# A change to a kernel

A Trainium2 kernel in raw Bass. Each change is traced through the code before it is run; then its result is given, and at the end why.

## The inputs

From the reference program:

~~~python
D_MODEL = 2048
BATCH = 1
SEQ = 256
DEPTH = 1
DEC_BATCH = 8
DEC_SEQ = 4
PAST_LEN = 2048
PAGE_SIZE = 128
N_META = 16
D_ATTN = D_MODEL // 2
N_HEADS = 8
HEAD_DIM = D_ATTN // (2 * N_HEADS)
D_CONV = D_MODEL - D_ATTN
CONV_W = 31
D_FF = 4 * D_MODEL
D_IN = 3 * D_ATTN + 2 * D_CONV
Q_BLOCK = 128
EPS = 1e-6
NEG_INF = -1e30
kernel_name = "hymba_diffattn_conformer_step"
_drawn_inputs = setup_inputs
def setup_inputs(seed: int = 0) -> dict:
    key = jax.random.key(seed)
    ks = jax.random.split(key, 24)
    f32 = jnp.float32
    n_pages = PAST_LEN // PAGE_SIZE
    n_used = DEC_BATCH * n_pages
    n_phys = n_used + max(1, n_used // 4)
    nrm = lambda k, s, sc: jax.random.normal(k, s, f32) * sc
    page_table = jax.random.permutation(ks[5], n_phys)[:n_used].reshape(DEC_BATCH, n_pages).astype(jnp.int32)
    return {
        "x_prompt": nrm(ks[0], (BATCH, SEQ, D_MODEL), 1.0),
        "x_sample": nrm(ks[1], (DEC_BATCH, DEC_SEQ, D_MODEL), 1.0),
        "cache_k": nrm(ks[2], (DEPTH, n_phys, PAGE_SIZE, 2 * N_HEADS, HEAD_DIM), 1.0),
        "cache_v": nrm(ks[3], (DEPTH, n_phys, PAGE_SIZE, N_HEADS, 2 * HEAD_DIM), 1.0),
        "state_conv": nrm(ks[4], (DEPTH, DEC_BATCH, CONV_W - 1, D_CONV), 0.5),
        "page_table": page_table,
        "meta_tokens": nrm(ks[6], (N_META, D_MODEL), 1.0),
        "attn_norm": 1.0 + nrm(ks[7], (DEPTH, D_MODEL), 0.02),
        "w_in": nrm(ks[8], (DEPTH, D_MODEL, D_IN), D_MODEL ** -0.5),
        "q_norm": 1.0 + nrm(ks[9], (DEPTH, HEAD_DIM), 0.02),
        "k_norm": 1.0 + nrm(ks[10], (DEPTH, HEAD_DIM), 0.02),
        "lambda_q1": nrm(ks[11], (DEPTH, HEAD_DIM), 0.1),
        "lambda_k1": nrm(ks[12], (DEPTH, HEAD_DIM), 0.1),
        "lambda_q2": nrm(ks[13], (DEPTH, HEAD_DIM), 0.1),
        "lambda_k2": nrm(ks[14], (DEPTH, HEAD_DIM), 0.1),
        "attn_subln": 1.0 + nrm(ks[15], (DEPTH, 2 * HEAD_DIM), 0.02),
        "dw_w": nrm(ks[16], (DEPTH, CONV_W, D_CONV), CONV_W ** -0.5),
        "dw_b": nrm(ks[17], (DEPTH, D_CONV), 0.02),
        "conv_ln_g": 1.0 + nrm(ks[18], (DEPTH, D_CONV), 0.02),
        "conv_ln_b": nrm(ks[19], (DEPTH, D_CONV), 0.02),
        "w_out": nrm(ks[20], (DEPTH, D_ATTN + D_CONV, D_MODEL), (D_ATTN + D_CONV) ** -0.5),
        "mlp_norm": 1.0 + nrm(ks[21], (DEPTH, D_MODEL), 0.02),
        "w_up": nrm(ks[22], (DEPTH, D_MODEL, D_FF), D_MODEL ** -0.5),
        "w_down": nrm(ks[23], (DEPTH, D_FF, D_MODEL), D_FF ** -0.5),
    }
def setup_inputs(seed=0):
    import zlib
    import numpy as np
    out = dict(_drawn_inputs(seed))
    spreads = {}
    factors = {'q_norm': 4.788,
     'lambda_k2': 3.01,
     'attn_subln': 5.583,
     'dw_b': 3.783,
     'conv_ln_g': 6.409,
     'conv_ln_b': 7.408,
     'mlp_norm': 3.364}
    for name, (base, spread) in spreads.items():
        noise = np.random.default_rng([zlib.crc32(name.encode()), seed]).standard_normal(out[name].shape)
        drawn = base * np.exp(spread * noise) if base else spread * noise
        out[name] = __import__('jax').numpy.asarray(drawn.astype(out[name].dtype))
    for name, factor in factors.items():
        out[name] = (out[name] * factor).astype(out[name].dtype)
    return out
~~~

## The kernel

This version passes the check below. Parts that the changes do not touch are left out, as marked.

~~~python
from contextlib import ExitStack
import concourse.bass as bass
import concourse.mybir as mybir
F32 = mybir.dt.float32
F32R = mybir.dt.float32r
I32 = mybir.dt.int32
ALU = mybir.AluOpType
ACT = mybir.ActivationFunctionType
AX = mybir.AxisListType.X
ds = bass.ds
P = 128
EPS = 1e-6
NEG_INF = -1e30
LAMBDA_INIT = 0.2
N_META = 16
SEQ = 256
N_SEQ = 8
DEC = 4
N_SMP = N_SEQ * DEC
T_P = N_META + SEQ
T = T_P + N_SMP
T_OUT = T - N_META
# ... lines 23 to 28 left out
TAPS = 31
D_FF = 8192
D_IN = 3 * D_ATTN + 2 * D_CONV
N_PAGES = 16
VC = 512
MT = VC // P
CK = 2
NC = KT // CK
RAW = 4
SPL = 2
KR = 4
# ... lines 40 to 44 left out
PAST = N_PAGES * P
SG = 4
NG = N_PAGES // SG
# ... lines 48 to 52 left out
HB = 4
ATT_S = PAIR_V
CONV_S = 4
# ... lines 56 to 70 left out
NAT = [(0, 128), (128, 128), (256, 16), (T_P, N_SMP)]
def build_step(nc, x_prompt, x_sample, cache_k, cache_v, state_conv, page_table, meta_tokens,
# ... lines 73 to 76 left out
    with ctx:
        def sb(name, shape, dt=F32):
            return ctx.enter_context(nc.sbuf_tensor(name, shape, dt))
# ... lines 80 to 86 left out
        def sem(name):
            return ctx.enter_context(nc.semaphore(name))
        ident = sb("ident", [P, P])
        ones = sb("ones", [P, P])
        new_mask = sb("new_mask", [N_SMP, N_SEQ, DEC])
# ... lines 92 to 99 left out
        pages_sb = sb("pages_sb", [1, N_SEQ * N_PAGES], I32)
# ... lines 101 to 109 left out
        (v_nat, k_nat, prob, probT, causal), (a_hi, a_lo) = aliased(
            [("v_nat", [P, 4, D_ATTN], F32), ("k_nat", [P, 4, D_ATTN], F32), ("prob", [P, 2, T_P], F32),
# ... lines 112 to 116 left out
        (x_nat, st_nat), (y_nat, y_smp), (page,) = aliased(
            [("x_nat", [P, 3, D], F32), ("st_nat", [120, 2, D_CONV], F32)],
            [("y_nat", [P, 2, D], F32), ("y_smp", [N_SMP, D], F32)],
# ... lines 120 to 124 left out
        pT = sb("pT", [P, N_PAGES, SC])
        s_rows = sb("s_rows", [SC, PAST + N_SMP])
# ... lines 127 to 133 left out
        s_cur = sb("s_cur", [N_SMP, SC])
        o_rows = sb("o_rows", [SC, 4 * P])
        s_new = sb("s_new", [N_SMP, N_SEQ, N_H, QC])
# ... lines 137 to 144 left out
        v_st = flat_tmp[:, 2 * SEQ:2 * SEQ + 3 * P].rearrange("p (i d) -> p i d", d=P)
        sq_st = flat_tmp[:, 7 * P:9 * P]
        acc = ctx.enter_context(nc.psum_tensor("acc", [P, MT, 512], F32))
# ... lines 148 to 167 left out
        acc_free = sem("acc_free")
# ... lines 169 to 183 left out
        exp_ok = sem("exp_ok")
        sel_v = sem("sel_v")
        pt_mm = sem("pt_mm")
        pt_a = sem("pt_a")
        pt_d = sem("pt_d")
        an_mm = sem("an_mm")
        sn_t = sem("sn_t")
        sn_a = sem("sn_a")
        an_ok = sem("an_ok")
        pv_mm = sem("pv_mm")
        or_ok = sem("or_ok")
        ex_mm = sem("ex_mm")
        o_ok = sem("o_ok")
        gate_e = sem("gate_e")
# ... lines 198 to 208 stand in the diff
        pa_exp = sem("pa_exp")
        pa_v = sem("pa_v")
        pa_t = sem("pa_t")
        pa_tc = sem("pa_tc")
        pa_o = sem("pa_o")
        pa_oc = sem("pa_oc")
        nw_m = sem("nw_m")
        nw_v = sem("nw_v")
        sub_sq = sem("sub_sq")
        sub_mm = sem("sub_mm")
        sub_rt = sem("sub_rt")
        sub_v = sem("sub_v")
        cv_p = sem("cv_p")
        cv_s = sem("cv_s")
# ... lines 223 to 249 left out
        def w_chunk(w, row, col):
            return w[ds(row, CK * P), ds(col, VC)].rearrange("(k p) n -> p k n", p=P)
        block = ctx.enter_context(nc.Block())
        @block.sync
        def _(sp):
# ... lines 255 to 259 left out
            def load_page(s, j, keys, wait=None):
                r = sp.value_load(pages_sb[0:1, ds(N_PAGES * s + j, 1)], min_val=0, max_val=n_phys - 1)
                src = k_pages if keys else v_pages
                slot = j % KR + (0 if keys else KR)
                if wait:
                    sp.wait_ge(*wait)
                sp.dma_start(page[:, slot], src[ds(r, 1)].rearrange("a p n -> p (a n)"))\
                  .then_inc(page_in[slot], 16)
            xp = x_prompt[0]
            sp.dma_start(x_nat[0:N_META, 0, :], meta_tokens).then_inc(x_in[0], 16)
            sp.dma_start(x_nat[N_META:P, 0, :], xp[0:P - N_META, :]).then_inc(x_in[0], 16)
            sp.dma_start(x_nat[:, 1, :], xp[P - N_META:2 * P - N_META, :]).then_inc(x_in[1], 16)
            sp.dma_start(x_nat[0:16, 2, :], xp[2 * P - N_META:SEQ, :]).then_inc(x_in[2], 16)
# ... lines 273 to 286 left out
            def body(ks, vs, n, nxt=None, first=False):
                for j in range(N_PAGES + 2):
                    if ks is not None and j < N_PAGES:
                        load_page(ks, j, True, None if first and j < KR else (kT_mm[1], N_PAGES * ks + j - KR + 1))
                    if vs is not None and j >= 2:
                        i = j - 2
                        load_page(vs, i, False, (pv_mm, KR + N_PAGES * vs + i - KR + 1))
                    if n is not None and j % 2 == 1 and j < N_PAGES:
# ... lines 295 to 337 left out
        def _(pool):
            def row(v):
                return v.rearrange("(a n) -> a n", n=P)
            pool.dma_start(vec_nat[V_ATTN:V_ATTN + 16, :], row(attn_norm[0])).then_inc(small_in, 16)
            pool.dma_start(vec_nat[V_MLP:V_MLP + 16, :], row(mlp_norm[0])).then_inc(small_in, 16)
            pool.dma_start(vec_nat[V_DWB:V_DWB + 8, :], row(dw_b[0])).then_inc(small_in, 16)
            pool.dma_start(vec_nat[V_LNG:V_LNG + 8, :], row(conv_ln_g[0])).then_inc(small_in, 16)
            pool.dma_start(vec_nat[V_LNB:V_LNB + 8, :], row(conv_ln_b[0])).then_inc(small_in, 16)
            pool.dma_start(vec_nat[V_SUB:V_SUB + 1, :], attn_subln).then_inc(small_in, 16)
            for half in range(2):
                pool.dma_start(vec_nat[V_Q:V_Q + 1, HD * half:HD * (half + 1)], q_norm).then_inc(small_in, 16)
                pool.dma_start(vec_nat[V_K:V_K + 1, HD * half:HD * (half + 1)], k_norm).then_inc(small_in, 16)
# ... lines 350 to 355 left out
            pool.affine_select(out=ident[:], in_=ident[:], compare_op=ALU.not_equal, fill=1.0, base=0,
                               pattern=[[-1, P]], channel_multiplier=1).then_inc(consts, 1)
            pool.affine_select(out=new_mask[:], in_=new_mask[:], compare_op=ALU.is_ge, fill=NEG_INF, base=0,
# ... lines 359 to 364 left out
            pool.affine_select(out=new_mask[:], in_=new_mask[:], compare_op=ALU.is_ge, fill=NEG_INF, base=0,
# ... lines 366 to 369 left out
            pool.affine_select(out=pick[:], in_=pick[:], compare_op=ALU.not_equal, fill=1.0, base=0,
                               pattern=[[-DEC, 2], [-QC, N_H], [-1, DEC]], channel_multiplier=1).then_inc(consts, 1)
            for b in range(2):
                for s in range(4):
                    pool.dma_start(st_nat[30 * s:30 * (s + 1), b, :], st[4 * b + s]).then_inc(state_in, 16)
            pool.dma_start(cw_nat[:, :], dw_w[0]).then_inc(state_in, 16)
            pool.dma_start(pages_sb[0:1, :], page_table.rearrange("s (a n) -> a (s n)", a=1)).then_inc(pages_in, 16)
            for i, v in enumerate((lambda_q1, lambda_q2, lambda_k1, lambda_k2)):
                pool.dma_start(lam_in[0:1, i, :], v).then_inc(state_in, 16)
            kp = k_prompt[0, 0].rearrange("t h d -> t (h d)")
            vp = v_prompt[0, 0].rearrange("t h d -> t (h d)")
            ks = k_sample[0].rearrange("b t h d -> (b t) (h d)")
            vs = v_sample[0].rearrange("b t h d -> (b t) (h d)")
            for s in range(N_SEQ):
# ... lines 384 to 391 stand in the diff
            pool.wait_ge(acc_ok, MT * Q_V)
            pool.memset(causal[:], 0.0).then_inc(causal_ok, 1)
            pool.wait_ge(causal_ok, 1)
            pool.affine_select(out=causal[:], in_=causal[:], compare_op=ALU.is_ge, fill=NEG_INF, base=0,
# ... lines 396 to 403 stand in the diff
                    .then_inc(kc_out, 16)
            pool.wait_ge(gate_v, 24)
            pool.wait_ge(set_v, 9)
            pool.tensor_copy(ext[:, :, :, TAPS - 1:], z[:, 24:32, PAD + T_P:ZW].rearrange("p c (s t) -> p c s t", t=DEC))\
                .then_inc(cv_s, 1)
            full = [P, 8, N_SEQ, DEC]
            bias = vec[:, V_DWB:V_DWB + 8].unsqueeze(2).unsqueeze(3).to_broadcast(full)
            pool.wait_ge(nat_mm, 8)
            pool.tensor_copy(c_smp, bias).then_inc(cv_s, 1)
            for j in range(TAPS):
                tap = taps[:, :, j:j + 1].unsqueeze(3).to_broadcast(full)
                pool.wait_ge(cv_s, 2 + 2 * j)
                pool.tensor_tensor(c_prod[:], ext[:, :, :, j:j + DEC], tap, ALU.mult).then_inc(cv_s, 1)
# ... lines 417 to 419 left out
        def _(pe):
# ... lines 421 to 424 left out
            def products(n, kt, hi, lo, c0, width, tile=None):
                slot = kt // CK % SPL
                if kt % CK == 0:
                    pe.wait_ge(lo_ok, RAW + NC * n + kt // CK + 1)
                for m in range(MT):
                    if kt == 0:
                        pe.wait_ge(acc_free, MT * n + m + 1)
                    wh = w_hi[:, slot, kt % CK, P * m:P * (m + 1)]
                    wl = w_lo[:, slot, kt % CK, P * m:P * (m + 1)]
                    t = kt if tile is None else tile
                    ah, al = hi[:, t, c0:c0 + width], lo[:, t, c0:c0 + width]
                    out = acc[:, m, 0:width]
# ... lines 437 to 441 left out
                    elif kt % CK == CK - 1 and m == MT - 1:
# ... lines 443 to 448 left out
            for kt in range(KT):
                if kt >= 4:
                    pe.wait_ge(x_kept, kt - 3)
                for t, (t0, n) in enumerate(TOK):
                    last = transpose(acc[:, kt % 4, t0:t0 + n], x_nat[0:n, t, P * kt:P * (kt + 1)],
# ... lines 454 to 456 left out
            for kt in range(KT):
# ... lines 458 to 473 left out
                if kt == 8:
                    pe.wait_ge(set_v, 14)
                    for t, (t0, n) in enumerate(TOK):
# ... lines 477 to 487 left out
            for h in range(N_H):
                for i in range(2):
                    rows = slice(HD * i, HD * (i + 1))
                    last = mm(aux[0:N_SMP, i, 0:N_SEQ * N_H * DEC].rearrange("p (s h t) -> p s h t", h=N_H, t=DEC)[:, :, h, :],
                              z[rows, 8 + h, PAD + T_P:PAD + T],
                              z[rows, h, PAD + T_P:PAD + T].rearrange("p (s t) -> p s t", t=DEC), start=True, stop=True)
# ... lines 494 to 498 left out
            def turn_keys(s, j):
                pe.wait_ge(page_in[j % KR], 16 * (NG * s + j // KR + 1))
                for half in range(2):
                    pe.wait_ge(kT_ok[half], N_PAGES * s + j + 1)
                    for h in range(4):
                        last = transpose(aux[:, half, P * h:P * (h + 1)],
                                         page[:, j % KR, P * (4 * half + h):P * (4 * half + h + 1)], ident[:])
                    last.then_inc(kT_mm[half], 1)
            def score(s, j):
                pe.wait_ge(kT_ok[0], 1 + N_PAGES * s + j + 1)
                pe.wait_ge(kT_ok[1], 1 + N_PAGES * s + j + 1)
# ... lines 510 to 517 left out
            def turn_probs(s, half):
                if half == 0:
# ... lines 520 to 522 left out
                for g in (2 * half, 2 * half + 1):
# ... lines 524 to 529 left out
            def new_keys(vs, ks):
                if vs is not None:
# ... lines 532 to 535 left out
                    mm(aux[0:N_SMP, 3, SC:SC + N_H * DEC], s_rows[:, PAST:PAST + N_SMP],
                       pick_s[:].rearrange("p a c t -> p (a c t)"), start=True, stop=True).then_inc(an_mm, 1)
                if ks is not None:
                    pe.wait_ge(qc_ok, 3 * (ks + 1))
                    pe.sem_inc(pe_go, 1)
                    transpose(aux[0:SC, 3, 0:N_SMP], s_cur[:], ident[0:N_SMP, 0:N_SMP]).then_inc(sn_t, 1)
            def values(s, j, keys):
# ... lines 543 to 547 left out
                for half in range(2):
                    rows = slice(SC // 2 * half, SC // 2 * (half + 1))
                    last = mm(aux[rows, 3, :], pT[:, j, rows], page[:, KR + j % KR, 512 * half:512 * (half + 1)],
                              start=(j == 0), stop=(j == N_PAGES - 1))
                last.then_inc(pv_mm, 1)
            def body(ks, vs, n, middle=None, end=None, finish=None):
                for j in range(N_PAGES):
# ... lines 555 to 570 left out
                if middle:
                    middle(N_PAGES)
                if ks is not None:
                    score(ks, N_PAGES - 1)
                if vs is not None:
                    values(vs, N_PAGES - 2, ks is not None)
                    values(vs, N_PAGES - 1, ks is not None)
                    if finish:
                        finish()
                    pe.wait_ge(or_ok, vs + 1)
                    for c in range(4):
                        last = mm(aux[:, 3, 0:N_H * DEC].rearrange("p (a c t) -> p a c t", a=2, c=4)[:, :, c, :],
                                  o_rows[:, P * c:P * (c + 1)], pick_s[:, :, c, :], start=True, stop=True)
                    last.then_inc(ex_mm, 1)
            body(0, None, ATT_FIRST)
            with pe.Fori(0, PAIR_V) as s:
                body(s + 1, s, s + ATT_FIRST + 1)
            pe.wait_ge(acc_free, MT * (Q_V + 1))
            b = 0
            for base, parts in ((16, NAT), (8, NAT), (24, ((T_P - 32, 32), (T_P, N_SMP)))):
                if base == 24:
                    pe.wait_ge(gate_v, 24)
# ... lines 593 to 610 stand in the diff
                    for k0, k1 in ((0, nk - P), (nk - P, nk)):
                        mm(acc[:, i, k0:k1], q_st[:, i, P * blk:P * (blk + 1)],
                           z[:, ds(8 + h, 1), PAD + k0:PAD + k1].rearrange("p a t -> p (a t)"),
                           start=True, stop=(k0 == 0))
                    mm(acc[:, i, nk - P:nk], ident[:], causal[:], start=False, stop=True).then_inc(pa_s, 1)
            def key_tiles(blk):
                return [(0, P), (P, P), (2 * P, N_META)] if blk else [(0, P), (P, N_META)]
            def p_turn(u, blk):
                pe.wait_ge(pa_v, 4 * (u + 1))
                pe.wait_ge(pa_tc, 1 + 2 * u)
                for i, (k0, n) in enumerate(key_tiles(blk)):
                    last = transpose(acc[0:n, 2, P * i:P * (i + 1)], prob[:, 0, k0:k0 + n], ident[:])
                last.then_inc(pa_t, 1)
# ... lines 624 to 629 stand in the diff
                    last = mm(acc[:, 3, 0:P], v_st[0:n, i, :], probT[0:n, i, :],
                              start=(i == 0), stop=(i == len(tiles) - 1))
                last.then_inc(pa_o, 1)
            def sub_sum(h):
                pe.wait_ge(sub_sq, h + 1)
# ... lines 635 to 652 stand in the diff
                if j == 3:
                    pe.wait_ge(cv_s, CV_S)
                    pe.wait_ge(cv_p, 8 * TAPS)
                    pe.wait_ge(pa_exp, 1 + 4 * N_H)
                    for c in range(8):
                        last = mm(acc[:, 0, 0:T_OUT], ones[:], z[:, 16 + c, 0:T_OUT], start=(c == 0), stop=(c == 7))
                    last.then_inc(ln_mm, 1)
                if j in (6, 7):
                    for c in range(4 * (j - 6), 4 * (j - 5)):
                        pe.wait_ge(ln_sq, c + 1)
                        last = mm(acc[:, 1, 0:T_OUT], ones[:], tmp[:, c % 4, 0:T_OUT], start=(c == 0), stop=(c == 7))
                        last.then_inc(ln_mm, 1)
            body(N_SEQ - 1, N_SEQ - 2, None, end=layer_sums)
            def new_values(j):
                if j == 3:
                    pe.wait_ge(an_ok, N_SEQ)
                    for h in range(N_H):
                        last = mm(aux[:, 1, 0:N_SEQ * N_H * DEC].rearrange("p (s h t) -> p s h t", h=N_H, t=DEC)[:, :, h, :],
                                  v_nat[0:N_SMP, 0, P * h:P * (h + 1)], a_new[:, :, DEC * h:DEC * (h + 1)],
# ... lines 672 to 715 left out
            for g in range(4):
                pe.wait_ge(acc_free, MT + MT * (MLP_V0 + N_QTR * QTR_N - DOWN_N + g + 1))
                for i, (t0, n) in enumerate(((N_META, P), (N_META + P, P), (T_P, N_SMP))):
# ... lines 719 to 730 left out
        def _(act):
            fn = nc.scalar.activation
            def hi(n, j):
                act.wait_ge(raw_in[j % RAW], 16 * (NC // RAW * n + j // RAW + 1))
                free(act, n, j)
                nc.scalar.copy(w_hi[:, j % SPL], raw[:, j % RAW]).then_inc(hi_ok, 1)
# ... lines 737 to 740 left out
            act.sem_inc(pa_exp, 1)
# ... lines 742 to 752 left out
            for t, (_, n) in enumerate(TOK):
# ... lines 754 to 763 left out
            with act.Fori(1, ATT_FIRST) as n:
                for m in range(MT):
                    act.wait_ge(acc_free, MT + MT * (n - 1) + m + 1)
                    act.wait_ge(nrm_v, 1 + 2 * MT * (n - 1))
                    fn(tmp[:, m, :], z[:, ds(MT * (n - 1) + m, 1), PAD:ZW].rearrange("p a t -> p (a t)"),
# ... lines 769 to 780 left out
            def body(ks, vs, n, beside=None, after=None):
                def group(g):
                    act.wait_ge(sc_mm, 2 + N_PAGES * ks + SG * (g + 1))
                    if vs is not None:
                        act.wait_ge(pt_mm, NG * vs + g + 1)
                    nc.scalar.copy(s_rows[:, SG * P * g:SG * P * (g + 1)], aux[0:SC, 2, :]).then_inc(s_ev, 1)
                for j in range(N_PAGES):
                    if ks is not None:
                        act.wait_ge(kT_mm[0], N_PAGES * ks + j + 1)
                        act.wait_ge(sc_mm, N_PAGES * ks + j + 1)
                        nc.scalar.copy(kT[:, j % 2, 0:4, :], aux[:, 0, :].rearrange("p (h k) -> p h k", h=4))\
                            .then_inc(kT_ok[0], 1)
                    if ks is not None and n is None:
                        act.wait_ge(kT_mm[1], N_PAGES * ks + j + 1)
                        act.wait_ge(sc_mm, N_PAGES * ks + j + 1)
                        nc.scalar.copy(kT[:, j % 2, 4:8, :], aux[:, 1, :].rearrange("p (h k) -> p h k", h=4))\
                            .then_inc(kT_ok[1], 1)
                    if vs is not None and j == 0:
                        act.wait_ge(pt_mm, NG * vs + 2)
                        nc.scalar.copy(pT[:, 0:8, :], aux[:, 3, :].rearrange("p (j c) -> p j c", c=SC)).then_inc(pt_a, 1)
# ... lines 801 to 809 left out
                if beside:
                    beside(N_PAGES)
                if n is not None:
                    hi(n + 1, 1)
                if ks is not None:
                    group(NG - 1)
                    act.wait_ge(nm_ok, ks + 1)
                    for g in range(NG + 1):
                        keys = s_rows[:, SG * P * g:SG * P * (g + 1)] if g < NG else s_rows[:, PAST:PAST + N_SMP]
                        act.wait_ge(s_ev, 1 + NG * (ks + 1))
                        act.wait_ge(sn_a, ks + 1)
                        fn(keys, keys, ACT.Exp, bias=neg_max[:, 0:1], accum_out=s_sum[:, g:g + 1]).then_inc(exp_ok, 1)
                if after:
                    after()
            body(0, None, ATT_FIRST)
            with act.Fori(0, Z_VISITS - ATT_FIRST - 1) as s:
                body(s + 1, s, s + ATT_FIRST + 1)
            with act.Fori(Z_VISITS - ATT_FIRST - 1, PAIR_V) as s:
                n = s + ATT_FIRST + 1
                body(s + 1, s, n)
                for m in range(MT):
                    act.wait_ge(acc_free, MT + MT * n + m + 1)
                    fn(tmp[:, m, :], tmp[:, m, :], ACT.Exp, scale=-1.0).then_inc(gate_e, 1)
            b = 0
# ... lines 834 to 857 stand in the diff
                full = blk + 1
                act.wait_ge(pa_t, u + 1)
                nc.scalar.copy(probT[:, 0:full, :], acc[:, 2, 0:P * full].rearrange("p (a q) -> p a q", q=P))\
                    .then_inc(pa_tc, 1)
                nc.scalar.copy(probT[0:N_META, full, :], acc[0:N_META, 2, P * full:P * (full + 1)]).then_inc(pa_tc, 1)
            def sub_square(h):
                act.wait_ge(pa_oc, 1 + 2 * (h + 1))
                act.sem_inc(act_go, 1)
                fn(sq_st, z[:, ds(h, 1), PAD + N_META:PAD + T_P].rearrange("p a t -> p (a t)"), ACT.Square)\
                    .then_inc(sub_sq, 1)
            def sub_root(h):
                act.wait_ge(sub_mm, h + 1)
                sqrt(sq_st, acc[:, 3, P:3 * P], P).then_inc(sub_rt, 1)
            with act.Fori(ATT_S, ATT_S + 2) as s:
                u0, h0 = 2 * HB * (s - ATT_S), HB * (s - ATT_S)
                def attend(j):
                    k = j // 2
                    if j % 2 == 0:
                        if j:
                            p_copy(u0 + k - 1, (k - 1) % 2)
# ... lines 878 to 890 stand in the diff
                if j in (5, 7):
                    for c in range(2 * (j - 5), 2 * (j - 5) + 4):
                        act.wait_ge(ln_v, c + 1)
                        if c >= 4:
                            act.wait_ge(ln_mm, 1 + c - 3)
                        fn(tmp[:, c % 4, 0:T_OUT], z[:, 16 + c, 0:T_OUT], ACT.Square).then_inc(ln_sq, 1)
                if j == 8:
                    act.wait_ge(ln_mm, 9)
                    sqrt(rstd[:, 0:T_OUT], acc[:, 1, 0:T_OUT], D_CONV).then_inc(ln_rt, 1)
                if 10 <= j < 14:
                    for c in (2 * (j - 10), 2 * (j - 10) + 1):
                        act.wait_ge(ln_n, 1 + 2 * (c + 1))
                        if c >= 4:
                            act.wait_ge(ln_s, 3 * (c - 3))
                        fn(tmp[:, c % 4, 0:T_OUT], z[:, 16 + c, 0:T_OUT], ACT.Exp, scale=-1.0).then_inc(ln_e, 1)
            body(N_SEQ - 1, N_SEQ - 2, None, layer_norm)
            def round_conv(j):
                if j == 2:
# ... lines 909 to 911 left out
                    for c in range(8):
                        nc.scalar.copy(a_hi[:, 8 + c, 0:T_OUT], z[:, 16 + c, 0:T_OUT]).then_inc(a_hi_ok, 1)
            body(None, N_SEQ - 1, None, round_conv)
            act.wait_ge(nw_v, 1)
            fn(flat_tmp[:, 0:2 * P].rearrange("p (h t) -> p h t", h=N_H), z[:, 0:8, PAD + T_P:ZW], ACT.Square)\
# ... lines 917 to 920 left out
            def round_heads(j):
                if j < 7:
                    for h in (2 * (j - 3), 2 * (j - 3) + 1):
                        act.wait_ge(sub_v, 2 * N_H + 2)
                        nc.scalar.copy(a_hi[:, h, 0:T_OUT], z[:, h, PAD + N_META:ZW]).then_inc(a_hi_ok, 1)
# ... lines 926 to 933 left out
            def squares(n, i0):
                for m in range(MT):
                    act.wait_ge(acc_free, MT + MT * n + m + 1)
                    act.wait_ge(x2_mm, 1 + i0)
                    fn(tmp[:, m, 0:T_OUT], xT[:, ds(i0 + m, 1), N_META:T].rearrange("p a t -> p (a t)"), ACT.Square)\
                        .then_inc(x2_sq, 1)
            def operand(kt):
                fn(a_hi[:, kt, 0:T_OUT], xT[:, kt, N_META:T], ACT.Copy, scale=vec[:, V_MLP + kt:V_MLP + kt + 1])\
# ... lines 942 to 955 left out
            def up(n, q, u, between=None):
                visit(n, between=between, pre=2)
                for m in range(MT):
# ... lines 959 to 964 left out
                    nc.scalar.copy(h_hi[:, ds(MT * u + m, 1), :].rearrange("p a t -> p (a t)"),
# ... lines 966 to 986 left out
            for b in range(0, 12, 2):
                g, i = b // 3, b % 3
                n = P if i < 2 else N_SMP
                dst = y_nat[:, i, VC * g:VC * (g + 1)] if i < 2 else y_smp[:, VC * g:VC * (g + 1)]
                act.wait_ge(y_mm, b + 1)
                nc.scalar.copy(dst, aux[0:n, b % 4, :]).then_inc(y_a, 1)
        @block.vector
        def _(dve):
# ... lines 995 to 999 left out
            dve.sem_inc(pa_oc, 1)
# ... lines 1001 to 1006 left out
            def take(n, dst, plain=None):
                for m in range(MT):
                    dve.wait_ge(acc_ok, MT * n + m + 1)
                    v.tensor_tensor(dst(m), acc[:, m, 0:T], rstd[:], ALU.mult).then_inc(acc_free, 1)
            def z_tile(i):
                return z[:, ds(i, 1), PAD:ZW].rearrange("p a t -> p (a t)")
            dve.wait_ge(set_t, 1)
            v.tensor_copy(vec[:], aux[:, 0, 0:N_VEC]).then_inc(set_v, 1)
            for kt in range(KT):
                dve.wait_ge(x_turned, kt + 1)
                v.tensor_copy(xT[:, kt, :], acc[:, kt % 4, 0:T]).then_inc(x_kept, 1)
# ... lines 1018 to 1048 left out
            for t, (_, n) in enumerate(TOK):
# ... lines 1050 to 1060 left out
            with dve.Fori(1, ATT_FIRST) as n:
# ... lines 1062 to 1069 left out
                for m in range(MT):
                    dve.wait_ge(nrm_v, done + m + 1)
                    i = MT * (n - 1) + m
                    v.scalar_tensor_tensor(z_tile(i), z_tile(i), qk_gain[:, ds(i, 1)], tmp[:, m, :],
# ... lines 1074 to 1081 left out
            for i in range(2):
                v.tensor_tensor(s_new[:, :, :, DEC * i:DEC * (i + 1)],
                                aux[0:N_SMP, i, 0:N_SEQ * N_H * DEC].rearrange("p (s h t) -> p s h t", h=N_H, t=DEC),
                                new_mask[:].unsqueeze(2).to_broadcast([N_SMP, N_SEQ, N_H, DEC]), ALU.add)\
# ... lines 1086 to 1096 left out
            def conv_tap(base, i, ch, j):
                def tile(t, c0):
                    return z[:, ds(t, 1), c0:c0 + SEQ].rearrange("p a t -> p (a t)")
                src, dst = tile(24 + ch, 2 + j), tile(16 + ch, 0)
                w = taps[:, ds(ch, 1), j:j + 1].rearrange("p a t -> p (a t)")
                if j == 0:
                    v.tensor_scalar(dst, src, w, vec[:, ds(V_DWB + ch, 1)], ALU.mult, ALU.add).then_inc(cv_p, 1)
                else:
                    v.scalar_tensor_tensor(dst, src, w, dst, ALU.mult, ALU.add).then_inc(cv_p, 1)
            def body(ks, vs, n, beside=None, finish=None):
# ... lines 1107 to 1110 left out
                if ks is not None:
                    dve.wait_ge(sc_mm, 2 + N_PAGES * ks)
                    if vs is not None:
                        dve.wait_ge(sn_t, ks)
                    for i in range(2):
                        rows = slice(HD * i, HD * (i + 1))
                        v.tensor_copy(q_cur[rows, :].rearrange("p (h c) -> p h c", h=N_H)[:, :, DEC * i:DEC * (i + 1)],
                                      z[rows, 0:8, ds(PAD + T_P + DEC * ks, DEC)]).then_inc(qc_ok, 1)
                    v.tensor_copy(s_cur[:], s_new[:, ds(ks, 1)].rearrange("p a h c -> p (a h c)")).then_inc(qc_ok, 1)
                for j in range(N_PAGES):
                    if ks is not None and n is not None:
                        dve.wait_ge(kT_mm[1], N_PAGES * ks + j + 1)
                        dve.wait_ge(sc_mm, N_PAGES * ks + j + 1)
                        v.tensor_copy(kT[:, j % 2, 4:8, :], aux[:, 1, :].rearrange("p (h k) -> p h k", h=4))\
                            .then_inc(kT_ok[1], 1)
                    if j == 1:
                        if vs is not None:
# ... lines 1128 to 1133 left out
                            v.tensor_copy(a_new[:, ds(vs, 1)].rearrange("p a c -> p (a c)"),
                                          aux[0:N_SMP, 3, SC:SC + N_H * DEC]).then_inc(an_ok, 1)
                        if ks is not None:
                            dve.wait_ge(sn_t, ks + 1)
                            v.tensor_copy(s_rows[:, PAST:PAST + N_SMP], aux[0:SC, 3, 0:N_SMP]).then_inc(sn_a, 1)
# ... lines 1139 to 1147 left out
                if beside:
                    beside(N_PAGES)
                if ks is not None:
                    group(NG - 1)
                    dve.wait_ge(sn_a, ks + 1)
                    v.tensor_reduce(s_max[:, NG:NG + 1], s_rows[:, PAST:PAST + N_SMP], AX, ALU.max).then_inc(s_mx, 1)
# ... lines 1154 to 1159 left out
                if vs is not None:
                    dve.wait_ge(pv_mm, KR + N_PAGES * (vs + 1))
                    v.tensor_copy(o_rows[:], aux[0:SC, 3, :]).then_inc(or_ok, 1)
                    dve.wait_ge(ex_mm, vs + 1)
                    v.tensor_copy(o_cache[:, ds(vs, 1), :].rearrange("p a c -> p (a c)"), aux[:, 3, 0:N_H * DEC])\
# ... lines 1165 to 1178 left out
                body(s + 1, s, s + ATT_FIRST + 1, finish=lambda: take_z(s + ATT_FIRST + 1))
            with dve.Fori(Z_VISITS - ATT_FIRST - 1, PAIR_V) as s:
                n = s + ATT_FIRST + 1
                body(s + 1, s, n, finish=lambda: take(n, lambda m: tmp[:, m, :]))
                g0 = 3 * MT * (n - Z_VISITS)
                for m in range(MT):
                    dve.wait_ge(gate_e, MT * (n - Z_VISITS) + m + 1)
                    v.tensor_scalar(tmp[:, m, :], tmp[:, m, :], 1.0, None, ALU.add).then_inc(gate_v, 1)
                for m in range(MT):
                    dve.wait_ge(gate_v, g0 + m + 1)
                    v.reciprocal(tmp[:, m, :], tmp[:, m, :]).then_inc(gate_v, 1)
                for m in range(MT):
                    dve.wait_ge(gate_v, g0 + MT + m + 1)
                    t = z_tile(24 + MT * (n - Z_VISITS) + m)
# ... lines 1193 to 1205 stand in the diff
                    dve.wait_ge(pa_s, 2 * u + i + 1)
                    v.tensor_reduce(pstat[:, i:i + 1], acc[:, i, 0:nk], AX, ALU.max, negate=True).then_inc(pa_max, 1)
            def p_diff(u, blk):
                nk = N_META + P * (blk + 1)
                p1, p2 = prob[:, 0, 0:nk], prob[:, 1, 0:nk]
                dve.wait_ge(pa_exp, 1 + 2 * (u + 1))
                v.reciprocal(pstat[:, 2:4], pstat[:, 2:4]).then_inc(pa_v, 1)
                dve.wait_ge(pa_v, 4 * u + 1)
                v.tensor_tensor(pstat[:, 3:4], pstat[:, 3:4], neg_lam[:], ALU.mult).then_inc(pa_v, 1)
                v.tensor_scalar(p1, p1, pstat[:, 2:3], None, ALU.mult).then_inc(pa_v, 1)
                dve.wait_ge(pa_v, 4 * u + 3)
                v.scalar_tensor_tensor(p1, p2, pstat[:, 3:4], p1, ALU.mult, ALU.add).then_inc(pa_v, 1)
            def p_take(u, h, blk):
                c0 = PAD + N_META + P * blk
                dve.wait_ge(pa_o, u + 1)
                v.tensor_copy(z[:, ds(h, 1), c0:c0 + P].rearrange("p a t -> p (a t)"), acc[:, 3, 0:P]).then_inc(pa_oc, 1)
            def sub_norm(h):
                o = z[:, ds(h, 1), PAD + N_META:PAD + T_P].rearrange("p a t -> p (a t)")
                dve.wait_ge(sub_rt, 1 + h + 1)
                v.reciprocal(sq_st, sq_st).then_inc(sub_v, 1)
                dve.wait_ge(sub_v, 2 * h + 1)
                v.scalar_tensor_tensor(o, o, vec[:, V_SUB:V_SUB + 1], sq_st, ALU.mult, ALU.mult).then_inc(sub_v, 1)
            with dve.Fori(ATT_S, ATT_S + 2) as s:
                u0, h0 = 2 * HB * (s - ATT_S), HB * (s - ATT_S)
                work = iter([(i, i // CONV_S, i % CONV_S) for i in range(CONV_S * TAPS)])
                base = CONV_S * TAPS * (s - ATT_S)
                def conv(count):
                    for _ in range(count):
                        item = next(work, None)
                        if item:
                            i, j, c = item
# ... lines 1237 to 1255 stand in the diff
            def layer_norm(j):
                if j == 4:
                    dve.wait_ge(ln_mm, 1)
                    for c in range(8):
                        v.scalar_tensor_tensor(conv_t[c], acc[:, 0, 0:T_OUT], -1.0 / D_CONV, conv_t[c],
                                               ALU.mult, ALU.add).then_inc(ln_v, 1)
                if j == 9:
                    dve.wait_ge(ln_rt, 1)
                    v.reciprocal(rstd[:, 0:T_OUT], rstd[:, 0:T_OUT]).then_inc(ln_n, 1)
                    dve.wait_ge(ln_n, 1)
                    for c in range(8):
                        v.scalar_tensor_tensor(conv_t[c], conv_t[c], vec[:, V_LNG + c:V_LNG + c + 1],
                                               rstd[:, 0:T_OUT], ALU.mult, ALU.mult).then_inc(ln_n, 1)
                        dve.wait_ge(ln_n, 1 + 2 * c + 1)
# ... lines 1270 to 1290 left out
            o_smp = z[:, 0:8, PAD + T_P:ZW]
# ... lines 1292 to 1304 left out
            def rest_heads(j):
                if j < 7:
                    for h in (2 * (j - 3), 2 * (j - 3) + 1):
                        rest(8 + h, h, z[:, h, PAD + N_META:ZW])
            def add_x(n, i0):
                for m in range(MT):
                    x = xT[:, ds(i0 + m, 1), N_META:T].rearrange("p a t -> p (a t)")
                    dve.wait_ge(acc_ok, MT * n + m + 1)
                    v.tensor_tensor(x, x, acc[:, m, 0:T_OUT], ALU.add).then_inc(acc_free, 1)
# ... lines 1314 to 1324 left out
            def operand(kt):
                dve.wait_ge(a_hi_ok, 2 * KT + kt + 1)
                v.scalar_tensor_tensor(a_lo[:, kt, 0:T_OUT], xT[:, kt, N_META:T], vec[:, V_MLP + kt:V_MLP + kt + 1],
# ... lines 1328 to 1338 left out
            def up(n, q, u, between=None):
                def take_up():
                    for m in range(MT):
                        dve.wait_ge(acc_ok, MT * n + m + 1)
                        v.scalar_tensor_tensor(tmp[:, m, 0:T_OUT], acc[:, m, 0:T_OUT], 0.0, rstd[:, 0:T_OUT],
                                               ALU.max, ALU.mult).then_inc(acc_free, 1)
                visit(n, take_up, between=between, pre=2)
                for m in range(MT):
# ... lines 1347 to 1349 left out
                    t = lambda h: h[:, ds(MT * u + m, 1), :].rearrange("p a t -> p (a t)")
# ... lines 1351 to 1375 left out
            for b in range(1, 12, 2):
                g, i = b // 3, b % 3
                n = P if i < 2 else N_SMP
# ... lines 1379 to 1384 left out
_OUTS = [(1, SEQ, D), (N_SEQ, DEC, D), (1, 1, T_P, 2 * N_H, HD), (1, 1, T_P, N_H, 2 * HD),
         (1, 1, TAPS - 1, D_CONV), (1, N_SEQ, DEC, 2 * N_H, HD), (1, N_SEQ, DEC, N_H, 2 * HD),
         (1, N_SEQ, TAPS - 1, D_CONV)]
def kernel(**inputs):
# ... lines 1389 to 1397 left out
    for i, shape in enumerate(_OUTS):
# ... lines 1399 to 1402 left out
~~~

## The check

Each version is built for the chip and then run in the instruction-level simulator with its race detector on. The run must end, and the outputs must be finite and agree with the reference within bounds. A version can fail by a data race, a semaphore race, a deadlock, NaN or inf, wrong values, a read of memory that it has not written, or a refusal by the build. The simulator fills memory that was never written with NaN and refuses most reads of bytes that still belong to an earlier tile.

## Change 1, to the kernel above

~~~diff
--- before.py
+++ after.py
@@ -198,11 +198,11 @@
         gate_v = sem("gate_v")
         nat_mm = sem("nat_mm")
         nat_a = sem("nat_a")
-        nat_d = sem("nat_d")
         lam_v = sem("lam_v")
         lam_a = sem("lam_a")
         lam_m = sem("lam_m")
-        st_ok = sem("st_ok")
+        sq_ok = sem("sq_ok")
+        sv_ok = sem("sv_ok")
         zq_ok = sem("zq_ok")
         pa_s = sem("pa_s")
         pa_max = sem("pa_max")
@@ -384,8 +384,7 @@
                 pool.dma_start(conv_sample[0, s, 0:TAPS - 1 - DEC, :], st[s, DEC:TAPS - 1, :]).then_inc(kc_out, 16)
             def store(which, buf, prompt, smp, signal):
                 for i, (t0, n) in enumerate(NAT):
-                    pool.wait_ge(nat_a, 4 * which + i + 1)
-                    pool.wait_ge(nat_d, 4 * which + i + 1)
+                    pool.wait_ge(nat_a, 2 * (4 * which + i + 1))
                     dst = prompt[t0:t0 + n, :] if i < 3 else smp
                     slot = i if which else (i + 1) % 4
                     pool.dma_start(dst, buf[0:n, slot, :]).then_inc(signal, 16)
@@ -396,8 +395,7 @@
                                pattern=[[-1, P]], channel_multiplier=1).then_inc(causal_ok, 1)
             store(0, v_nat, vp, vs, v_out)
             store(1, k_nat, kp, ks, kc_out)
-            pool.wait_ge(nat_a, 10)
-            pool.wait_ge(nat_d, 10)
+            pool.wait_ge(nat_a, 20)
             pool.dma_start(conv_prompt[0, 0], k_nat[64 - (TAPS - 1):64, 2, :]).then_inc(kc_out, 16)
             for s in range(N_SEQ):
                 pool.dma_start(conv_sample[0, s, TAPS - 1 - DEC:TAPS - 1, :], k_nat[32 + DEC * s:32 + DEC * s + DEC, 3, :])\
@@ -593,18 +591,17 @@
                 for t0, n in parts:
                     for half in range(2):
                         if b >= 4:
-                            pe.wait_ge(nat_a if b % 2 == 0 else nat_d, (b - 4) // 2 + 1)
+                            pe.wait_ge(nat_a, b - 3)
                         for h in range(4):
                             last = transpose(acc[0:n, b % 4, P * h:P * (h + 1)],
                                              z[:, base + 4 * half + h, PAD + t0:PAD + t0 + n], ident[:])
                         last.then_inc(nat_mm, 1)
                         b += 1
-            pe.wait_ge(nat_a, 10)
-            pe.wait_ge(nat_d, 10)
+            pe.wait_ge(nat_a, 20)
             pe.wait_ge(causal_ok, 2)
             def p_score(u, h, blk):
                 nk = N_META + P * (blk + 1)
-                pe.wait_ge(st_ok, 4 * (h + 1))
+                pe.wait_ge(sq_ok, 2 * (h + 1))
                 pe.wait_ge(pa_exp, 1 + 2 * u)
                 pe.sem_inc(pe_go, 1)
                 for i in range(2):
@@ -624,6 +621,7 @@
             def p_out(u, h, blk):
                 tiles = key_tiles(blk)
                 pe.wait_ge(pa_tc, 1 + 2 * (u + 1))
+                pe.wait_ge(sv_ok, 2 * (h + 1))
                 pe.wait_ge(pa_oc, 1 + u)
                 pe.wait_ge(sub_rt, 1 + h)
                 for i, (k0, n) in enumerate(tiles):
@@ -635,18 +633,23 @@
                 mm(acc[:, 3, P:3 * P], ones[:], sq_st, start=True, stop=True).then_inc(sub_mm, 1)
             with pe.Fori(ATT_S, ATT_S + 2) as s:
                 u0, h0 = 2 * HB * (s - ATT_S), HB * (s - ATT_S)
+                def out(k):
+                    p_out(u0 + k, h0 + k // 2, k % 2)
                 def middle(j):
-                    if j % 2 == 0 and j >= 2:
-                        k = j // 2 - 1
-                        p_out(u0 + k, h0 + k // 2, k % 2)
+                    if j % 2 == 0 and 2 <= j < N_PAGES:
+                        p_turn(u0 + j // 2 - 1, (j // 2 - 1) % 2)
+                        if j % 4 == 2 and j > 2:
+                            sub_sum(h0 + j // 4 - 1)
+                    elif j % 2 and j > 1:
+                        out(j // 2 - 1)
+                    elif j == N_PAGES:
+                        out(N_PAGES // 2 - 1)
                 def end(j):
                     k = j // 2
                     if j % 2 == 0:
                         p_score(u0 + k, h0 + k // 2, k % 2)
-                    else:
+                    elif j == N_PAGES - 1:
                         p_turn(u0 + k, k % 2)
-                        if j % 4 == 1 and j > 1:
-                            sub_sum(h0 + j // 4 - 1)
                 body(s + 1, s, None, middle, end)
                 sub_sum(h0 + HB - 1)
             def layer_sums(j):
@@ -834,24 +837,27 @@
             for base, row, parts in ((16, 0, NAT), (8, 0, NAT), (24, 32, ((T_P - 32, 32), (T_P, N_SMP)))):
                 for i, (_, n) in enumerate(parts):
                     buf, slot = (v_nat, (i + 1) % 4) if base == 16 else (k_nat, i if base == 8 else i + 2)
-                    act.wait_ge(nat_mm, b + 1)
-                    nc.scalar.copy(buf[row:row + n, slot, 0:512], acc[0:n, b % 4, :]).then_inc(nat_a, 1)
-                    b += 2
-            def stage(h):
+                    for half in range(2):
+                        act.wait_ge(nat_mm, b + 1)
+                        nc.scalar.copy(buf[row:row + n, slot, 512 * half:512 * (half + 1)], acc[0:n, b % 4, :])\
+                            .then_inc(nat_a, 1)
+                        b += 1
+            def stage_q(h):
                 act.wait_ge(zq_ok, 1)
-                act.wait_ge(pa_oc, 1 + 2 * h)
-                act.wait_ge(nat_d, 4)
+                act.wait_ge(pa_exp, 1 + 4 * h)
                 for i in range(2):
                     rows = slice(HD * i, HD * (i + 1))
                     nc.scalar.copy(q_st[rows, i, :],
                                    z[rows, ds(h, 1), PAD + N_META:PAD + T_P].rearrange("p a t -> p (a t)"))\
-                        .then_inc(st_ok, 1)
-                nc.scalar.copy(v_st[:, 0:2, :], v_nat[:, 1:3, ds(P * h, P)]).then_inc(st_ok, 1)
-                nc.scalar.copy(v_st[0:N_META, 2, :], v_nat[0:N_META, 3, ds(P * h, P)]).then_inc(st_ok, 1)
+                        .then_inc(sq_ok, 1)
+            def stage_v(h):
+                act.wait_ge(pa_oc, 1 + 2 * h)
+                nc.scalar.copy(v_st[:, 0:2, :], v_nat[:, 1:3, ds(P * h, P)]).then_inc(sv_ok, 1)
+                nc.scalar.copy(v_st[0:N_META, 2, :], v_nat[0:N_META, 3, ds(P * h, P)]).then_inc(sv_ok, 1)
             def p_exp(u, blk):
                 nk = N_META + P * (blk + 1)
                 for i in range(2):
-                    act.wait_ge(pa_max, 2 * (u + 1))
+                    act.wait_ge(pa_max, 2 * u + i + 1)
                     fn(prob[:, i, 0:nk], acc[:, i, 0:nk], ACT.Exp, bias=pstat[:, i:i + 1],
                        accum_out=pstat[:, 2 + i:3 + i]).then_inc(pa_exp, 1)
             def p_copy(u, blk):
@@ -878,13 +884,16 @@
                         if j % 4 == 2 and j > 2:
                             sub_root(h0 + j // 4 - 1)
                         if j % 4 == 0 and j < N_PAGES:
-                            stage(h0 + j // 4)
+                            stage_q(h0 + j // 4)
+                        if j % 4 == 2:
+                            stage_v(h0 + j // 4)
                     else:
                         p_exp(u0 + k, k % 2)
                         if j % 4 == 1 and j > 1:
                             sub_square(h0 + j // 4 - 1)
+                    if j == N_PAGES:
+                        sub_square(h0 + HB - 1)
                 def last_head():
-                    sub_square(h0 + HB - 1)
                     sub_root(h0 + HB - 1)
                 body(s + 1, s, None, attend, last_head)
             def layer_norm(j):
@@ -1193,13 +1202,7 @@
                     v.tensor_tensor(t, t, tmp[:, m, :], ALU.mult).then_inc(gate_v, 1)
             dve.wait_ge(gate_v, 24)
             v.memset(q_st, 0.0).then_inc(zq_ok, 1)
-            b = 0
-            for base, row, parts in ((16, 0, NAT), (8, 0, NAT), (24, 32, ((T_P - 32, 32), (T_P, N_SMP)))):
-                for i, (_, n) in enumerate(parts):
-                    buf, slot = (v_nat, (i + 1) % 4) if base == 16 else (k_nat, i if base == 8 else i + 2)
-                    dve.wait_ge(nat_mm, b + 2)
-                    v.tensor_copy(buf[row:row + n, slot, 512:1024], acc[0:n, (b + 1) % 4, :]).then_inc(nat_d, 1)
-                    b += 2
+            dve.wait_ge(nat_mm, 8)
             def p_max(u, blk):
                 nk = N_META + P * (blk + 1)
                 for i in range(2):
@@ -1237,19 +1240,23 @@
                             if i >= CONV_S:
                                 dve.wait_ge(cv_p, base + i - CONV_S + 1)
                             conv_tap(base, i, CONV_S * (s - ATT_S) + c, j)
+                def take_unit(k):
+                    p_take(u0 + k, h0 + k // 2, k % 2)
                 def attend(j):
-                    k = j // 2
-                    if j % 2 == 0:
-                        conv(4)
-                        if j:
-                            p_take(u0 + k - 1, h0 + (k - 1) // 2, (k - 1) % 2)
-                        if j % 4 == 2 and j > 2:
+                    if j == N_PAGES:
+                        take_unit(N_PAGES // 2 - 1)
+                    elif j % 2 == 0:
+                        conv(8)
+                    else:
+                        k = j // 2
+                        p_max(u0 + k, k % 2)
+                        if j > 1:
+                            take_unit(k - 1)
+                        conv(2)
+                        p_diff(u0 + k, k % 2)
+                        if j % 4 == 3 and j > 3:
                             sub_norm(h0 + j // 4 - 1)
-                        conv(4)
-                    else:
-                        p_max(u0 + k, k % 2)
-                        conv(8)
-                        p_diff(u0 + k, k % 2)
+                        conv(6)
                 body(s + 1, s, None, attend)
                 sub_norm(h0 + HB - 1)
             conv_t = [z[:, 16 + c, 0:T_OUT] for c in range(8)]
~~~

### Trace

1. The diff, hunk by hunk.
 - Semaphores: `nat_d` goes; `st_ok` splits into `sq_ok` and `sv_ok`.
 - Pool stores wait `nat_a` at 2*(4*which+i+1), then 20.
 - PE transposes wait `nat_a >= b - 3`, then 20.
 - `p_score` waits `sq_ok`; `p_out` also waits `sv_ok`.
 - PE `middle`/`end`: `p_turn` moves to even j, `p_out` to odd j, `sub_sum` to j%4==2.
 - ACT copies both halves of every nat bank; `stage` splits into `stage_q` and `stage_v`; `p_exp` waits `2*u + i + 1`.
 - ACT `attend` is rearranged, with the last `sub_square` at j == 16.
 - DVE loses its nat copies and gains `wait_ge(nat_mm, 8)`; its `attend` is rearranged.

2. Nat counts. Parts are 4, 4 and 2, times two halves, so b runs 0 to 19. Copy b waits `nat_mm >= b + 1` and makes `nat_a` b+1. At PE b=4, bank 0 needs copy 0 and the wait is 1. At b=11, bank 3 needs copy 7 and the wait is 8. At b=19 the wait is 16, copy 15 of bank 3. All match.
 Pool, which=0, i=0: the wait of 2 covers both halves of slot 1. which=1, i=3: 16. The conv rows need copies 16 to 19, and the wait is 20. The ACT operands are the same PSUM-to-SBUF fp32 forms, with starts at partitions 0 and 32.

3. Waits that went with the DVE block. Formerly DVE passed `nat_mm` up to 20 before `conv_tap` overwrote z[16..23]. Can a tap now overwrite z[16+ch] while PE transposes it? Base 16 is b=0..7, so `nat_mm >= 8` covers those reads. Base 8 reads z[8..15], which attention only reads. Base 24 reads z[24..31], which taps only read. `p_take` writes z[0..7], which no transpose here reads. No hazard remains there.

4. Who orders v_nat before `stage_v`, now that `nat_d >= 4` is gone? ACT writes slots 1, 2 and 3 itself. Before `stage_v(0)` at j=2, ACT ran `p_exp(0)` at j=1, which waits `pa_max`, from DVE after `pa_s`, from PE after `pe.wait_ge(nat_a, 20)`. All copies have completed. That also covers zeroing and use of the tmp area, since `stage_q(0)` waited `zq_ok` earlier.

5. `q_st` reuse. `stage_q(h)` waits `pa_exp >= 1 + 4h` in place of `pa_oc`. Does that mean the last reader, `p_score(2h-1)`, is done? Each exponential i needs `pa_max` 2u+i+1, and each max needs `pa_s` 2u+i+1, counted on the last matmul of that i. Four exponentials per head therefore imply both units' scores are finished. For h=1 the wait is 5, reached by units 0 and 1, exponentials issued earlier on ACT at j=1 and j=3. z[h] is read before any take of that head, because take follows score, which follows `sq_ok`.

6. `v_st` reuse. `stage_v(h)` waits `pa_oc >= 1 + 2h`. At h=1 this is 3: takes 0 and 1, so outs 0 and 1 have read the old tile. `p_out(2)` needs `sv_ok` 4, made at ACT j=6. The columns of v_st (512..895) and sq_st (896..1151) do not meet.

7. The looser `p_exp`. Exponential 0 may run while DVE reduces bank 1. ACT reads bank 0, DVE reads bank 1, and PE may be writing bank 1 while DVE reads bank 0: different banks. The PSUM page of the Trainium skill says collisions are by bank and quadrant, so these are clear. In pstat, ACT writes column 2 while DVE writes column 1. Column 2 was last read by `p_diff(u-1)`; ACT passed `pa_t` in `p_copy(u-1)`, behind `pa_v` 4u. `p_max(u+1)` overwriting columns 0 and 1 follows the `pa_exp` wait of `p_diff(u)`. prob is likewise released by `p_copy` before the next `p_exp`.

8. Running the three engines, first trips.
 - PE: j=0 score 0; j=2 turn 0, score 1; j=3 out 0; j=4 turn 1, score 2; j=5 out 1; j=6 turn 2, sub_sum 0, score 3; j=7 out 2.
 - ACT: j=0 stage_q 0; j=1 exp 0; j=2 copy 0, stage_v 0; j=3 exp 1; j=4 copy 1, stage_q 1; j=5 exp 2, square 0; j=6 copy 2, root 0, stage_v 1; j=7 exp 3.
 - DVE: j=1 max 0, diff 0; j=3 max 1, take 0, diff 1; j=5 max 2, take 1, diff 2; j=7 max 3, take 2, diff 3, norm 0.
 Middle: square 0 needs `pa_oc` 3, take 1, out 1, with `pa_tc` 5 from copy 1 at j=4. sub_sum 0 needs that square. root 0 follows, then out 2 needs `sub_rt` 2. Every edge points backward. norm 0 needs `sub_rt` 2, made at ACT j=6.

9. The last trip. PE j=14 does turn 6, sub_sum 2 and score 7; j=15 does out 6, then turn 7; `middle(16)` does out 7, ahead of `score(ks, 15)`. DVE j=15 does max 7, take 6, diff 7, norm 2; `beside(16)` does take 7. ACT j=16 does copy 7, then square 3, which needs `pa_oc` 9 from take 7. out 7 needs copy 7 (`pa_tc` 17) and take 6 (`pa_oc` 8). No cycle among printed lines. root 3 in `last_head` waits for `sub_sum(h0 + HB - 1)` after PE's body, which does not wait for root 3. The calls inside the j loops lie in left-out lines 555-570, 801-809 and 1139-1147; the printed names assume one call per j.

10. Bank 3 and sq_st. Square 1 at j=9 waits `pa_oc` 5, made by take 3 at DVE j=9, after norm 0 at j=7 on DVE's strict FIFO queue. Square 3 waits take 7, after norm 2. In the second loop, square 4 waits take 9, after norm 3. sub_sum writes bank 3 only after the second take of its head; the next out waits root. probT: out k-1 precedes turn k on PE in every case (out 6 before turn 7 at j=15), and the TensorE page says matmuls complete in program order, so copy k cannot overwrite a live read.

11. Tap count. Even j from 0 to 14 gives 8*8 = 64; odd j gives (2+6)*8 = 64. 128 covers 4*31 = 124, so `cv_p` reaches 248 = 8*TAPS and `layer_sums` passes. The own-engine `cv_p` waits are unchanged.

12. Leftover names: no printed line of the new version uses `nat_d` or `st_ok`; the semaphore count is unchanged. The riskiest new access is `stage_q` overwriting `q_st` under PE; `act.wait_ge(pa_exp, 1 + 4 * h)` closes it through `pa_max` and `pa_s`. The residual risk is call placement in left-out body lines. The forecast is a pass.

Verdict before the run: it passes the check (chance of passing: 88 in 100).

### Result

The version passed the check.

## Why change 1 passed

A near version failed with a data race:

~~~text
RaceCondition: Single-core race (core 0)
WRITE(z) without proper synchronization with prior op READ(z) which is PE instruction #3527, but this WRITE is only synchronized with PE instructions through #3526.
Prior Instruction I-5047 :  PE Matmult wait:S[acc_free]>=44 out=[dt.float32@acc_set:[[2048, 128], [1, 128]]] in=[dt.float32@ident_set:[[128, 128], [1, 128]], dt.float32@z_set+5136:[[10240, 128], [1, 128]]] start_tensor_calc=True stop_tensor_calc=True is_transpose=True tile_size=(128, 128) tile_position=(0, 0) 
[cut]
~~~

From that version to this one (the hunks that bear on the fault; 7 others are left out):

~~~diff
--- before.py
+++ after.py
@@ -1192,4 +1203,5 @@
             dve.wait_ge(gate_v, 24)
             v.memset(q_st, 0.0).then_inc(zq_ok, 1)
+            dve.wait_ge(nat_mm, 8)
             def p_max(u, blk):
                 nk = N_META + P * (blk + 1)
~~~

The easiest break was the first DVE convolution tap. `conv_tap` writes tiles 16 to 23 of `z`, and the base-16 group of PE transposes reads those tiles. The DVE copies that change 1 deletes carried `dve.wait_ge(nat_mm, b + 2)`, up to 20, and so had ordered the two. The replacement is `dve.wait_ge(nat_mm, 8)`. Base 16 is four parts by two halves, so it gives increments 1 to 8. The later groups read tiles 8 to 15 and 24 to 31, which the taps never write, so 8 is enough.

The near version lacks that line. Its `attend` is not printed; in the version that passed, `attend(0)` goes straight to `conv(8)`, so without that line no printed DVE wait covers those transposes before the first tap. The message names a PE transpose reading `z_set+5136`. With a row of 10240 over 32 tiles, a tile is 320, and 5136 = 16·320 + 16, the start of tile 16's tokens. Its `acc_free>=44` fits the wait before the transpose loop, so it is likely the first transpose. The message does not name the writer; likely it is the first tap's `tensor_scalar`.

The deciding rule comes from the code and the message: a write needs a wait that covers the earlier engine's read. The split staging holds through `act.wait_ge(pa_exp, 1 + 4 * h)` and `pe.wait_ge(sv_ok, 2 * (h + 1))`.

On a chip. No chip run of this version is shown, and a pass in the simulator leaves that open.

The trace in hindsight. The forecast was right. Step 3 decided it: it asked which wait left with the DVE block and closed it with "`nat_mm >= 8` covers those reads", the very line the near version lacks. Recounted: b = 0 to 7 for base 16, 128 conv slots against 124 taps, `pa_oc` 9 for square 3, `pa_tc` 17 for out 7. Step 12 ranked `q_st` as the riskiest access, while the near run raced on a write to `z`, likely a tap's. Steps 8 to 10 rested on left-out body lines for where `middle`, `end` and `beside` are called; the pass settles for the simulator that those calls neither race nor deadlock.

To carry over. When a block of copies is moved off an engine, list the waits that leave with it and check that engine's next writes against the reads those waits had ordered. Then count how far any replacement wait must reach, as with 8 of the 20 `nat_mm` increments here.
